# A change to a kernel

A Trainium2 kernel in Tile for eight cores. Each change is traced through the code before it is run; then its result is given, and at the end why.

## The inputs

From the reference program:

~~~python
D_MODEL = 1024
BATCH = 1
SEQ = 512
DEPTH = 1
CHUNK = 64
MIX_WIDTH = D_MODEL
CONV_W = MIX_WIDTH // 2
LRU_W = MIX_WIDTH - CONV_W
N_CONV_HEADS = 8
N_LRU_HEADS = 8
CONV_HD = CONV_W // N_CONV_HEADS
LRU_HD = LRU_W // N_LRU_HEADS
SHORT_CONV_K = 3
LRU_CONV_K = 4
LRU_C = 8.0
N_IN = 3 * CONV_W + 2 * LRU_W
PEER_HEADS = 8
PEER_TOPK = 16
N_KEYS = 128
N_EXPERTS = N_KEYS * N_KEYS
PEER_DK = 128
PEER_DK_HALF = PEER_DK // 2
PEER_BLOCK = 128
EPS = 1e-6
kernel_name = "hybrid_conv_rglru_peer_adaln_block"
_drawn_inputs = setup_float32
def setup_float32(seed: int = 0) -> dict:
    key = jax.random.key(0)
    ks = jax.random.split(key, 24)
    f32 = jnp.float32
    L = DEPTH
    def nrm(k, shape, scale):
        return jax.random.normal(k, shape, f32) * scale
    a8 = jax.random.uniform(ks[13], (L, N_LRU_HEADS, LRU_HD), f32, 0.9, 0.999)
    a_base = a8 ** (1.0 / LRU_C)
    lru_lambda = jnp.log(a_base) - jnp.log1p(-a_base)
    return {
        "x": nrm(ks[0], (BATCH, SEQ, D_MODEL), 1.0),
        "c": nrm(ks[1], (BATCH, D_MODEL), 1.0),
        "w_ada": nrm(ks[2], (L, D_MODEL, 6 * D_MODEL), 0.5 * D_MODEL ** -0.5),
        "b_ada": nrm(ks[3], (L, 6 * D_MODEL), 0.02),
        "norm1_g": 1.0 + nrm(ks[4], (L, D_MODEL), 0.02),
        "w_in": nrm(ks[5], (L, D_MODEL, N_IN), D_MODEL ** -0.5),
        "conv_a_w": nrm(ks[6], (L, SHORT_CONV_K, CONV_W), SHORT_CONV_K ** -0.5),
        "conv_b_w": nrm(ks[7], (L, LRU_CONV_K, LRU_W), LRU_CONV_K ** -0.5),
        "conv_b_b": nrm(ks[8], (L, LRU_W), 0.02),
        "w_r": nrm(ks[9], (L, N_LRU_HEADS, LRU_HD, LRU_HD), LRU_HD ** -0.5),
        "b_r": nrm(ks[10], (L, N_LRU_HEADS, LRU_HD), 0.02),
        "w_i": nrm(ks[11], (L, N_LRU_HEADS, LRU_HD, LRU_HD), LRU_HD ** -0.5),
        "b_i": nrm(ks[12], (L, N_LRU_HEADS, LRU_HD), 0.02),
        "lru_lambda": lru_lambda,
        "gn_a": 1.0 + nrm(ks[14], (L, CONV_W), 0.02),
        "gn_b": 1.0 + nrm(ks[15], (L, LRU_W), 0.02),
        "w_out": nrm(ks[16], (L, MIX_WIDTH, D_MODEL), MIX_WIDTH ** -0.5),
        "norm2_g": 1.0 + nrm(ks[17], (L, D_MODEL), 0.02),
        "w_q": nrm(ks[18], (L, D_MODEL, PEER_HEADS * PEER_DK), D_MODEL ** -0.5),
        "sub_keys": nrm(ks[19], (L, PEER_HEADS, 2, N_KEYS, PEER_DK_HALF), PEER_DK_HALF ** -0.5),
        "expert_u": nrm(ks[20], (L, N_EXPERTS, D_MODEL), D_MODEL ** -0.5),
        "expert_v": nrm(ks[21], (L, N_EXPERTS, D_MODEL), PEER_HEADS ** -0.5),
        "final_g": 1.0 + nrm(ks[22], (D_MODEL,), 0.02),
    }
def setup_float32(seed=0):
    import zlib
    import numpy as np
    out = dict(_drawn_inputs(seed))
    spreads = {}
    factors = {'norm1_g': 5.495,
     'conv_b_b': 3.281,
     'b_r': 53.912,
     'b_i': 48.931,
     'gn_a': 22.112,
     'gn_b': 53.321,
     'norm2_g': 29.417,
     'final_g': 22.299}
    for name, (base, spread) in spreads.items():
        noise = np.random.default_rng([zlib.crc32(name.encode()), seed]).standard_normal(out[name].shape)
        drawn = base * np.exp(spread * noise) if base else spread * noise
        out[name] = __import__('jax').numpy.asarray(drawn.astype(out[name].dtype))
    for name, factor in factors.items():
        out[name] = (out[name] * factor).astype(out[name].dtype)
    return out
def setup_inputs():
    return {k: jnp.asarray(v).astype(jnp.bfloat16) for k, v in setup_float32(0).items()}
~~~

## The kernel

This version passes the check below. Parts that the changes do not touch are left out, as marked.

~~~python
from concourse import mybir
import concourse.bass as bass
from concourse.masks import make_identity
ALL = ("core_a", "core_b", "hbm")
GROUPS = [list(range(8))]
BF = mybir.dt.bfloat16
HF = mybir.dt.float16
F32 = mybir.dt.float32
I32 = mybir.dt.int32
ACT = mybir.ActivationFunctionType
OP = mybir.AluOpType
AX = mybir.AxisListType
EPS = 1e-6
NEG = -3.0e38
def input_shard_spec():
    return {
        "w_ada": (None, None, ALL),
        "b_ada": (None, ALL),
        "conv_a_w": (None, None, ALL),
        "conv_b_w": (None, None, ALL),
        "conv_b_b": (None, ALL),
        "w_r": (None, ALL, None, None),
# ... lines 23 to 29 left out
def kernel(tc, ins, outs):
    nc = tc.nc
    V, S, T, G = nc.vector, nc.scalar, nc.tensor, nc.gpsimd
    def coll(dst, src, stream=None, **kw):
        with tc.collective(replica_groups=GROUPS, shared_outs=[dst], sems=1, stream=stream) as cc:
            (r,) = cc.sems
            inc = cc.remote_dma_broadcast_einops(dst, src, remote_sem=r, **kw)
            cc.wait_inc(r, inc, acquire=[dst])
    pid = nc.sync.partition_id()
    with tc.sbuf_pool(name="const", bufs=1) as cp, \
# ... lines 40 to 42 left out
        def pa(shape, dt):
            return pp.tile(shape, dt, tag="a", bufs=2, name="psa")
        def pb(shape, dt):
            return pp.tile(shape, dt, tag="b", bufs=2, name="psb")
        def pc(shape, dt):
            return pp.tile(shape, dt, tag="c", bufs=4, name="psc")
        def pu2(shape, dt):
            return pp.tile(shape, dt, tag="u", bufs=2, name="psu")
        idf = cp.tile([128, 128], F32, name="idf")
        make_identity(nc, idf[:])
        with tc.sbuf_pool(name="front", bufs=1) as fp:
            crow = fp.tile([9, 128], BF, name="crow")
# ... lines 55 to 57 left out
            rowsA = fp.tile([32, 128], BF, name="rowsA")
            V.memset(rowsA[:], 0.0)
            rowsB = fp.tile([16, 128], BF, name="rowsB")
            wri = fp.tile([128, 2, 64], BF, name="wri")
            cbr = fp.tile([128, 64], BF, name="cbr")
            fgrow = cp.tile([8, 128], BF, name="fgrow")
# ... lines 64 to 80 left out
            def depend(late, early):
                tc.add_manual_dep(late.ins, early.ins.name,
                                  mybir.DependencyInfo(mybir.DependencyClass.Sync, mybir.DependencyReason.DATA), reason="throttle")
            def bulk(out, in_, window=5):
                d = nc.sync.dma_start(out=out, in_=in_)
                for gd in gates_on:
                    depend(d, gd)
                if len(queue) >= window:
                    tc.add_manual_dep(d.ins, queue[-window].ins.name,
                                      mybir.DependencyInfo(mybir.DependencyClass.Sync, mybir.DependencyReason.DATA), reason="throttle")
                queue.append(d)
                return d
            xt = fp.tile([128, 4, 1024], BF, name="xt")
            def loadx(lo):
                for tt in lo:
                    bulk(xt[:, tt, :], ins["x"][0, tt * 128:(tt + 1) * 128, :])
            wada = wp.tile([128, 8, 768], BF, tag="w16", bufs=2, name="wada")
            for k in range(8):
                bulk(wada[:, k, :], ins["w_ada"][0, k * 128:(k + 1) * 128, :])
            win = fp.tile([128, 8, 5, 64], BF, name="win")
            secs = (1, 3, 2, 4, 0)
            def loadw(slot):
                bulk(win[:, :, slot, :], ins["w_in"][0, :, bass.ds(pid * 64 + secs[slot] * 512, 64)].rearrange("(k p) c -> p k c", p=128))
# ... lines 104 to 106 left out
            def uvtile(nm):
                return wp.tile([128, 1024], BF, tag="uv", bufs=16, name=nm)
            us = []
            xown = fp.tile([128, 2, 256], BF, name="xown")
            def loadu(n, win_=5):
                for i in range(len(us), n):
                    u = uvtile("u")
                    bulk(u[:], ins["expert_u"][0, i * 128:(i + 1) * 128, :], win_)
                    us.append(u)
            keys = fp.tile([128, 4, 2, 2, 64], BF, name="keys")
            wq = wp.tile([128, 8, 1024], BF, tag="w16", bufs=2, name="wq")
            def loadug(lo, hi, gate):
                for i in range(lo, hi):
                    u = uvtile("u")
                    depend(bulk(u[:], ins["expert_u"][0, i * 128:(i + 1) * 128, :], 3), gate)
                    us.append(u)
            def loadwq(lo, hi, gate):
                for k in range(lo, hi):
                    d = bulk(wq[:, k, :], ins["w_q"][0, k * 128:(k + 1) * 128, :], 3)
                    depend(d, gate)
            idh = cp.tile([128, 128], HF, name="idh")
            idb = cp.tile([128, 128], BF, name="idb")
            epst = cp.tile([128, 1], F32, name="epst")
            V.memset(epst[:], EPS)
            dum = cp.tile([128, 1], F32, name="dum")
            def preload(fn):
                S.activation(dum[:], epst[:], fn)
            preload(ACT.Tanh)
            ones = cp.tile([128, 256], BF, name="ones")
            V.memset(ones[:], 1.0)
            qpad = cp.tile([128, 8, 2, 64], HF, name="qpad")
            V.memset(qpad[:], 0.0)
            cin = fp.tile([128, 515], HF, name="cin")
            L = slice(64, 128)
            C = slice(0, 64)
            V.memset(cin[L, 0:3], 0.0)
            cina = fp.tile([128, 514], HF, name="cina")
# ... lines 144 to 146 left out
            id2 = cp.tile([128, 64], BF, name="id2")
            id4 = cp.tile([128, 32], F32, name="id4")
            pair = cp.tile([128, 4, 32], F32, name="pair")
# ... lines 150 to 153 left out
            def warm(n, tag="u"):
                pw = (pc if tag == "c" else pu2)([128, 256], F32)
                for _ in range(2 * n):
                    T.matmul(pw[:], ones[:, 0:128], ones[:], start=True, stop=True)
# ... lines 158 to 160 left out
            ch = fp.tile([128, 8], F32, name="ch")
            V.tensor_scalar(ch[:], cT[:, 0:8], 0.5, None, OP.mult)
            cth = fp.tile([128, 8], F32, name="cth")
            S.activation(cth[:], cT[:, 0:8], ACT.Tanh, scale=0.5)
            lam = fp.tile([128, 1], F32, name="lam")[L, :]
            V.tensor_copy(lam, cT[L, 8:9])
            sm = fp.tile([128, 10], F32, name="sm")
            V.tensor_scalar(sm[L, 0:1], lam, -1.0, None, OP.mult)
            V.tensor_tensor(sm[L, 1:2], sm[L, 0:1], lam, OP.max)
            cact = fp.tile([128, 8], HF, name="cact")
# ... lines 171 to 175 left out
            mhalf = cp.tile([128, 1], F32, name="mhalf")
# ... lines 177 to 179 left out
            par = cp.tile([128, 32], F32, name="par")
# ... lines 181 to 189 left out
            cbh = fp.tile([128, 1], BF, name="cbh")
# ... lines 191 to 194 left out
            hb = fp.tile([128, 2], F32, name="hb")
            V.tensor_tensor(hb[L, :], hbp[L, :], par[L, 15:17], OP.add)
            V.tensor_scalar(hb[L, :], hb[L, :], 0.5, None, OP.mult)
            wg = fp.tile([128, 4, 2, 64], HF, name="wg")
            dg = fp.tile([128, 4, 64], HF, name="dg")
            da = fp.tile([128, 3, 64], HF, name="da")
            for t in range(4):
                V.tensor_scalar(wg[L, t, :, :], wri[L, :, :], par[L, 17 + t:18 + t], None, OP.mult)
            ss = fp.tile([128, 4], F32, name="ss")
            xn = xt[:].bitcast(HF)
            rs = fp.tile([128, 4], F32, name="rs")
            xnT = fp.tile([128, 8, 512], HF, name="xnT")
            def xsq(tt, eng):
                junk = fp.tile([128, 1024], BF, tag="junk", bufs=2, name="junk")
                if eng is S:
                    S.activation(junk[:], xt[:, tt, :], ACT.Square, accum_out=ss[:, tt:tt + 1])
                else:
                    V.scalar_tensor_tensor(junk[:], xt[:, tt, :], 1.0, xt[:, tt, :], OP.mult, OP.mult, accum_out=ss[:, tt:tt + 1])
            def xscale(tt, r):
                V.tensor_scalar(xn[:, tt, :], xt[:, tt, :], r, None, OP.mult)
            def xtr(tt):
                pt = pc([128, 8, 128], HF)
                for dt in range(8):
                    T.transpose(pt[:, dt, :], xn[:, tt, dt * 128:(dt + 1) * 128], idh[:])
                return pt
            def xev(tt, pt, eng):
                if eng is S:
                    S.activation(xnT[:, :, tt * 128:(tt + 1) * 128], pt[:], ACT.Copy)
                else:
                    V.tensor_copy(xnT[:, :, tt * 128:(tt + 1) * 128], pt[:])
# ... lines 225 to 229 left out
            adaown = fp.tile([128, 6], F32, name="adaown")
            gada = V.tensor_tensor(adaown[:], ps[:], par[:, 0:6], OP.add)
            ada = cp.tile([128, 8, 6], F32, name="ada")
# ... lines 233 to 235 left out
            par2 = cp.tile([128, 16], F32, name="par2")
# ... lines 237 to 252 left out
            wout = wp.tile([128, 8, 1024], BF, tag="w16", bufs=2, name="wout")
# ... lines 254 to 268 left out
            UT = wp.tile([128, 8, 2048], BF, name="UT")
            ucount = [0]
            pend = []
            def ut(tag=None, mid=None):
                i = ucount[0]
                ucount[0] += 1
                pt = (pc if tag == "c" else pu2)([128, 8, 128], BF)
                for dt in range(8):
                    if mid and dt == 6:
                        mid()
                    T.transpose(pt[:, dt, :], us[i][:, dt * 128:(dt + 1) * 128], idb[:])
                pend.append((i, pt))
            def uc(eng):
                i, pt = pend.pop(0)
                if eng is S:
                    S.activation(UT[:, :, i * 128:(i + 1) * 128], pt[:], ACT.Copy)
                else:
                    V.tensor_copy(UT[:, :, i * 128:(i + 1) * 128], pt[:])
            rlast = [None]
            def rsqrt(nm, src, scale, n):
                w = fp.tile([128, 2, n], F32, tag="rw" + nm, bufs=1, name="rw" + nm)
                V.tensor_scalar(w[:, 0, :], src, scale, EPS, OP.mult, OP.add)
                rlast[0] = G.tensor_tensor(w[:, 1, :], w[:, 0, :], mhalf[:].to_broadcast([128, n]), OP.pow)
                return w[:, 1, :]
            act = wp.tile([128, 16, 8, 4, 16], BF, name="act")
            umm = []
            ust = {}
            def uone(h, i):
                n = i % 2
                if n == 0:
                    ust[0] = pc([128, 2, 256], F32)
                pu = ust[0]
                while ucount[0] < min(16, i + 3):
                    ut()
                    uc(S)
                for dt in range(8):
                    mm = T.matmul(pu[:, n, :], UT[:, dt, i * 128:(i + 1) * 128], H[:, h, :, dt, :], start=(dt == 0), stop=(dt == 7))
                umm.append(mm)
                if n == 1:
                    S.activation(act[:, i - 1:i + 1, :, 2 * h:2 * h + 2, :].rearrange("p i r t q -> p i r (t q)"),
                                 pu[:].rearrange("p i (r t) -> p i r t", r=8), ACT.Gelu)
            def uphase(h, lo, hi):
                for i in range(2 * lo, 2 * hi):
                    uone(h, i)
            A1 = cp.tile([128, 8], F32, name="A1")
            V.scalar_tensor_tensor(A1[:], sc1, 1.0, par[:, 6:14], OP.add, OP.mult)
            sh1h = cp.tile([128, 8], HF, name="sh1h")
            wins = fp.tile([128, 8, 5, 64], HF, name="wins")
            V.tensor_copy(sh1h[:], sh1)
            A2 = cp.tile([128, 8], F32, name="A2")
            V.scalar_tensor_tensor(A2[:], sc2, 1.0, par2[:, 0:8], OP.add, OP.mult)
            def wscale(lo):
                for k in range(8):
                    if lo and k in (1, 4, 7):
                        S.activation(wins[:, k, lo:lo + 2, :], win[:, k, lo:lo + 2, :], ACT.Copy, scale=A1[:, k:k + 1])
                    else:
                        V.tensor_scalar(wins[:, k, lo:lo + 2, :], win[:, k, lo:lo + 2, :], A1[:, k:k + 1], None, OP.mult)
            zbp = pa([128, 4], F32)
            def zbias(c, m, w):
                for k in range(8):
                    T.matmul(zbp[0:m, c:c + 1], w(k), sh1h[:, k:k + 1], start=(k == 0), stop=(k == 7))
            zbias(0, 128, lambda k: win[:, k, 0:2, :].rearrange("p a b -> p (a b)"))
            warm(3)
            xev(0, pt0, S)
            wscale(0)
            zb = fp.tile([128, 4], F32, name="zb")
            xev(1, pt1, V)
            V.tensor_copy(zb[:, 0:1], zbp[:, 0:1])
            for t in range(4):
                V.tensor_scalar(dg[L, t, :], idf[L, 64:128], par[L, 17 + t:18 + t], None, OP.mult)
            wscale(2)
            for k in range(8):
                gw = G.tensor_scalar(wins[:, k, 4, :], win[:, k, 4, :], A1[:, k:k + 1], None, OP.mult)
            HS = (slice(0, 256), slice(256, 512))
            def ft(nm, dt=F32, shape=(128, 512)):
                return fp.tile(list(shape), dt, name=nm)
            Z = slice(0, 256)
            av, th, tr, ti, gr, gp, gt, iu, m2, gc = (ft(nm, F32, (128, 256)) for nm in ("av", "th", "tr", "ti", "gr", "gp", "gt", "iu", "m2", "gc"))
            hs, Y = ft("hs"), ft("Y")
            z3s = gc
            yr = ft("yr", HF)
            yn = ft("yn", HF)
            g1b = ft("g1b", F32, (128, 256))
            def zmm(h, lo):
                z = pc([128, 256], F32)
                for k in range(8):
                    T.matmul(z[:], wins[:, k, lo:lo + 2, :].rearrange("p a b -> p (a b)"), xnT[:, k, HS[h]], start=(k == 0), stop=(k == 7))
                return z
            def gates_mm(h):
                ri = pc([128, 2, 256], F32)
                for w in range(2):
                    for t in range(4):
                        T.matmul(ri[L, w, :], wg[L, t, w, :], cin[L, 256 * h + t:256 * h + t + 256], start=(t == 0), stop=(t == 3))
                xp = pa([128, 256], F32)
                for t in range(4):
                    T.matmul(xp[L, :], dg[L, t, :], cin[L, 256 * h + t:256 * h + t + 256], start=(t == 0), stop=False)
                T.matmul(xp[L, :], cbr[64:65, :], ones[64:65, :], start=False, stop=True)
                return ri, xp
            def ga_tr(h, ri):
                S.activation(tr[L, Z], ri[L, 0, :], ACT.Tanh, scale=0.5, bias=hb[L, 0:1])
                S.activation(ti[L, Z], ri[L, 1, :], ACT.Tanh, scale=0.5, bias=hb[L, 1:2])
            def ga_av(h):
                S.activation(av[L, Z], tr[L, Z], ACT.Exp, scale=sn, bias=sn)
                S.activation(th[L, Z], tr[L, Z], ACT.Tanh, scale=sp, bias=sp)
            def ga_gt(h):
                S.activation(gt[L, Z], gp[L, Z], ACT.Tanh, scale=0.7978845608028654 * 0.044715)
            def gate_dve(h, xp):
                V.scalar_tensor_tensor(iu[L, Z], ti[L, Z], 1.0, xp[L, :], OP.add, OP.mult)
                V.tensor_tensor(m2[L, Z], av[L, Z], av[L, Z], OP.mult)
                V.scalar_tensor_tensor(m2[L, Z], m2[L, Z], 1.0, th[L, Z], OP.add, OP.mult)
            def ev_cin(h, z1):
                V.tensor_scalar(cin[L, 3 + 256 * h:259 + 256 * h], z1[L, :], zb[L, 0:1], None, OP.add)
            def ev_gc(h, z1):
                S.activation(gc[C, Z], z1[C, :], ACT.Identity, bias=zb[C, 0:1])
            def ev_gr(h, z2):
                V.tensor_scalar(gr[L, Z], z2[L, :], zb[L, 1:2], None, OP.add)
            def ev_sq(h, z2):
                S.activation(gp[L, Z], z2[L, :], ACT.Square, bias=zb[L, 1:2])
            def ev_gp(h):
                V.scalar_tensor_tensor(gp[L, Z], gp[L, Z], 1.0 / 0.044715, gr[L, Z], OP.add, OP.mult)
            def ev_cina(h, z2):
                V.scalar_tensor_tensor(cina[C, 2 + 256 * h:258 + 256 * h], z2[C, :], zb[C, 1:2], gc[C, Z], OP.add, OP.mult)
            def zcmm(h):
                zc = pc([64, 2, 256], F32)
                for k in range(8):
                    T.matmul(zc[:, 0, :], wins[:, k, 4, :], xnT[:, k, HS[h]], start=(k == 0), stop=(k == 7))
                for t in range(3):
                    T.matmul(zc[:, 1, :], da[C, t, :], cina[C, 256 * h + t:256 * h + t + 256], start=(t == 0), stop=(t == 2))
                return zc
            def ev_gt(h):
                return V.scalar_tensor_tensor(gt[L, Z], gt[L, Z], 1.0, gr[L, Z], OP.add, OP.mult)
            def msqrt(h):
                S.activation(m2[L, Z], m2[L, Z], ACT.Sqrt, scale=0.25)
            def ev_z3(h, zc):
                S.activation(z3s[C, Z], zc[:, 0, :], ACT.Identity, bias=zb[C, 2:3])
            def lru_a(h):
                V.tensor_tensor(iu[L, Z], iu[L, Z], m2[L, Z], OP.mult)
            def lru_s(h):
                V.tensor_tensor_scan(hs[L, HS[h]], av[L, Z], iu[L, Z], 0.0 if h == 0 else hs[L, 255:256], OP.mult, OP.add)
            def lru_b(h, zc):
                V.tensor_tensor(Y[C, HS[h]], zc[:, 1, :], z3s[C, Z], OP.mult)
                V.scalar_tensor_tensor(Y[L, HS[h]], hs[L, HS[h]], 0.5, gt[L, Z], OP.mult, OP.mult)
            def ynorm_a(h):
                yt = pa([128, 256], F32)
                for t in range(2):
                    tt = h * 2 + t
                    T.transpose(yt[:, t * 128:(t + 1) * 128], Y[:, tt * 128:(tt + 1) * 128], idf[:])
                return yt
            def ynorm_s(h, yt):
                ysq = fp.tile([128, 256], F32, tag="ysq", bufs=2, name="ysq")
                S.activation(ysq[:], yt[:], ACT.Square)
                return ysq
            def ynorm_r(h, ysq):
                ys = fp.tile([128, 4], F32, tag="ys", bufs=2, name="ys")
                V.tensor_reduce(out=ys[:], in_=ysq[:].rearrange("p (a b) -> p a b", b=64), axis=AX.X, op=OP.add)
                if h == 0:
                    return rsqrt("y", ys[:], 1.0 / 64, 4)
                S.activation(ys[:], ys[:], ACT.Sqrt, scale=1.0 / 64, bias=epst[:])
                return ys[:]
            def ynorm_b(h, yt, rv):
                if h:
                    V.reciprocal(rv, rv)
                g = V.tensor_tensor(yn[:, HS[h]].rearrange("p (a b) -> p a b", b=64), yt[:].rearrange("p (a b) -> p a b", b=64),
                                    rv.unsqueeze(2).to_broadcast([128, 4, 64]), OP.mult)
                coll(yr[:, HS[h]], yn[:, HS[h]], stream="pf"[h], rearrange="R (S p) f -> S (R p) f", sizes=dict(S=8))
                return g
            x1 = ft("x1", F32, (128, 2, 256))
            h2s = [cp.tile([128, 8, 32], HF, name="h2_%d" % h) for h in range(2)]
            H = wp.tile([128, 2, 8, 8, 32], HF, name="H")
            x1F = cp.tile([128, 4, 128], F32, name="x1F")
            def yback(h):
                yT = pa([128, 2, 8, 16], HF)
                for t in range(2):
                    tt = h * 2 + t
                    T.transpose(yT[:, t, :, :].rearrange("p r q -> p (r q)"), yr[:, tt * 128:(tt + 1) * 128], idh[:])
                yTs = fp.tile([128, 8, 2, 16], HF, name="yTs%d" % h)
                V.tensor_tensor(yTs[:].rearrange("p r t q -> p t r q"), yT[:],
                                par2[:, 8:16].unsqueeze(1).unsqueeze(3).to_broadcast([128, 2, 8, 16]), OP.mult)
                return yTs
            def mix_mm(h, yTs):
                po = pc([128, 256], F32)
                for r in range(8):
                    for qd in range(4):
                        T.matmul(po[qd * 32:(qd + 1) * 32, :], yTs[:, r, :, :].rearrange("p t q -> p (t q)"),
                                 wout[:, r, qd * 256:(qd + 1) * 256], start=(r == 0), stop=(r == 7), skip_group_check=True,
                                 tile_position=(0, qd * 32))
                return po
            def mix_x(h, po):
                V.tensor_tensor(x1[:, h, :], po[:], g1b[:], OP.mult)
                V.tensor_tensor(x1[:, h, :], x1[:, h, :], xown[:, h, :], OP.add)
            def mix_s(h):
                s2 = fp.tile([128, 1], F32, name="s2_%d" % h)
                jk2 = fp.tile([128, 256], BF, tag="jk2", bufs=1, name="jk2")
                S.activation(jk2[:], x1[:, h, :], ACT.Square, accum_out=s2[:])
                return s2
            def norm2(h, s2):
                sps = pa([128, 1], F32)
                T.matmul(sps[:], pair[:].rearrange("p a b -> p (a b)"), s2[:], start=True, stop=True)
                return sps
            def norm2r(h, sps):
                if h == 0:
                    r2 = fp.tile([128, 1], F32, name="r2")
                    S.activation(r2[:], sps[:], ACT.Sqrt, scale=1.0 / 1024, bias=epst[:])
                    V.reciprocal(r2[:], r2[:])
                    return r2[:]
                return rsqrt("n", sps[:], 1.0 / 1024, 1)
            def norm2b(h, r2):
                xn2 = fp.tile([128, 256], HF, tag="xn2", bufs=2, name="xn2")
                V.tensor_scalar(xn2[:], x1[:, h, :], r2, None, OP.mult)
                return xn2
            def h2_t(h, xn2):
                pT = pa([128, 2, 4, 32], HF)
                for j in range(2):
                    T.transpose(pT[:, j, :, :].rearrange("p a b -> p (a b)"), xn2[:, j * 128:(j + 1) * 128], idh[:])
                return pT
            def h2_e(h, pT):
                hv = fp.tile([128, 4, 2, 32], F32, tag="hv", bufs=1, name="hv")
                V.tensor_tensor(hv[:], pT[:].rearrange("p j a b -> p a j b"),
                                A2[:].rearrange("p (a j) -> p a j", j=2).unsqueeze(3).to_broadcast([128, 4, 2, 32]), OP.mult)
                g = V.tensor_tensor(h2s[h][:], hv[:].rearrange("p a j b -> p (a j) b"), sh2.unsqueeze(2).to_broadcast([128, 8, 32]), OP.add)
                coll(H[:, h, :, :, :].rearrange("p r d t -> p r (d t)"), h2s[h][:].rearrange("p d t -> p (d t)"), stream="pf"[h], repeat="R p f -> S p R f")
                return g
            z1a = zmm(0, 0)
            ev_cin(0, z1a)
            ev_gc(0, z1a)
            z2a = zmm(0, 2)
            zbias(1, 128, lambda k: win[:, k, 2:4, :].rearrange("p a b -> p (a b)"))
            zbias(2, 64, lambda k: win[:, k, 4, :])
            xsq(3, S)
            ri0, xp0 = gates_mm(0)
            xsq(2, V)
            V.tensor_copy(zb[:, 1:2], zbp[:, 1:2])
            V.tensor_copy(zb[0:64, 2:3], zbp[0:64, 2:3])
            ev_sq(0, z2a)
            for t in range(1, 4):
                V.tensor_scalar(da[C, t - 1, :], idf[C, 0:64], par[C, 17 + t:18 + t], None, OP.mult)
            ut()
            rsw = rsqrt("x", ss[:, 2:4], 1.0 / 1024, 2)
            rsgate = rlast[0]
            gpid = nc.gpsimd.partition_id()
            def xown_load(hh):
                for qd in range(4):
                    for t2 in range(2):
                        depend(G.dma_start(out=xown[qd * 32 + t2 * 16:qd * 32 + t2 * 16 + 16, hh, :],
                                    in_=ins["x"][0, bass.ds(gpid * 16 + (hh * 2 + t2) * 128, 16), qd * 256:(qd + 1) * 256]), rsgate)
            xown_load(0)
            ev_gr(0, z2a)
            ev_gp(0)
            ev_cina(0, z2a)
            ga_tr(0, ri0)
            ga_av(0)
            ga_gt(0)
            xscale(2, rsw[:, 0:1])
            xscale(3, rsw[:, 1:2])
            zc0 = zcmm(0)
            pt2 = xtr(2)
            pt3 = xtr(3)
            gate_dve(0, xp0)
            ev_gt(0)
            uc(V)
            xev(2, pt2, V)
            msqrt(0)
            ev_z3(0, zc0)
            xev(3, pt3, S)
            preload(ACT.Tanh)
            ut()
            ut()
            gps = pc([128, 256], F32)
            def g1_mm(j):
                for qd in range(4):
                    T.matmul(gps[qd * 32:(qd + 1) * 32, j * 128:(j + 1) * 128], g1c[:, qd * 2 + j:qd * 2 + j + 1].to_broadcast([128, 32]),
                             idf[:], start=True, stop=True, skip_group_check=True, tile_position=(0, qd * 32))
            g1_mm(0)
            z1b = zmm(1, 0)
            g1_mm(1)
            S.activation(g1b[:], gps[:], ACT.Copy)
            lru_a(0)
            lru_s(0)
            lru_b(0, zc0)
            yt0 = ynorm_a(0)
            z2b = zmm(1, 2)
            uc(V)
            ev_cin(1, z1b)
            ysq0 = ynorm_s(0, yt0)
            ev_gc(1, z1b)
            rv0 = ynorm_r(0, ysq0)
            uc(V)
            ri1, xp1 = gates_mm(1)
            ev_gr(1, z2b)
            ev_sq(1, z2b)
            gy0 = ynorm_b(0, yt0, rv0)
            ev_gp(1)
            ev_cina(1, z2b)
            ga_tr(1, ri1)
            ga_av(1)
            ga_gt(1)
            zc1 = zcmm(1)
            loadug(8, 13, gy0)
            gate_dve(1, xp1)
            rsgate = ev_gt(1)
            xown_load(1)
            yT0 = yback(0)
            msqrt(1)
            ev_z3(1, zc1)
            ut()
            uc(S)
            lru_a(1)
            po0 = mix_mm(0, yT0)
            keyT = cp.tile([128, 8, 128], BF, name="keyT")
            kp = pc([128, 8, 128], BF)
            kv = keys[:].rearrange("n a c h d -> n (a c) (h d)")
            for s in range(8):
                T.transpose(kp[:, s, :], kv[:, s, :], idb[:])
            ut()
            mix_x(0, po0)
            s20 = mix_s(0)
            lru_s(1)
            V.tensor_tensor(Y[C, HS[1]], zc1[:, 1, :], z3s[C, Z], OP.mult)
            nm = []
            ut("c", lambda: nm.append(norm2(0, s20)))
            r20 = norm2r(0, nm[0])
            ut()
            xn20 = norm2b(0, r20)
            uc(S)
            V.scalar_tensor_tensor(Y[L, HS[1]], hs[L, HS[1]], 0.5, gt[L, Z], OP.mult, OP.mult)
            pT0 = h2_t(0, xn20)
            ut("c")
            yt1 = ynorm_a(1)
            gh0 = h2_e(0, pT0)
            uc(S)
            ysq1 = ynorm_s(1, yt1)
            ut()
            rv1 = ynorm_r(1, ysq1)
            ut("c")
            uc(V)
            uc(S)
            ut("c")
            gy1 = ynorm_b(1, yt1, rv1)
            loadwq(0, 8, gy1)
            uc(V)
            S.activation(keyT[:], kp[:], ACT.Copy)
            preload(ACT.Gelu)
            uone(0, 0)
            uc(V)
            ut()
            uc(V)
            uc(S)
            yT1 = yback(1)
            uone(0, 1)
            po1 = mix_mm(1, yT1)
            mix_x(1, po1)
            s21 = mix_s(1)
            ut()
            uone(0, 2)
            uc(V)
            sps1 = norm2(1, s21)
            r21 = norm2r(1, sps1)
            uone(0, 3)
            xn21 = norm2b(1, r21)
            pT1 = h2_t(1, xn21)
            gh1 = h2_e(1, pT1)
            loadug(13, 16, gh1)
            uone(0, 4)
            blk = cp.tile([128, 8, 16], F32, name="blk")
            oneh8 = cp.tile([8, 8, 16], F32, name="oneh8")
            gFs = cp.tile([128, 2, 128], F32, name="gFs")
            g2row = cp.tile([8, 128], F32, name="g2row")
            fgr = cp.tile([8, 128], F32, name="fgr")
            iotan = cp.tile([128, 128], I32, name="iotan")
            G.iota(iotan[:], pattern=[[1, 128]], base=0, channel_multiplier=0)
            iotab = cp.tile([128, 128], BF, name="iotab")
            iotax = cp.tile([128, 16, 64], BF, name="iotax")
            G.tensor_copy(iotax[:], iotan[:, 0:16].unsqueeze(2).to_broadcast([128, 16, 64]))
            code = cp.tile([128, 54], I32, name="code")
            G.iota(code[:, 0:16], pattern=[[1, 16]], base=0, channel_multiplier=0)
            G.iota(code[:, 16:24], pattern=[[1, 8]], base=16, channel_multiplier=0)
            G.iota(code[:, 24:34], pattern=[[16, 2], [1, 5]], base=32, channel_multiplier=0)
            G.iota(code[:, 34:46], pattern=[[16, 4], [1, 3]], base=64, channel_multiplier=0)
            G.iota(code[:, 46:54], pattern=[[16, 8]], base=128, channel_multiplier=0)
            selw = cp.tile([128, 240], BF, name="selw")
            G.memset(selw[:], 0.0)
            mask2 = cp.tile([128, 2], BF, name="mask2")
            G.memset(mask2[:], 0.0)
            G.memset(mask2[0:64, 0:1], 1.0)
            G.memset(mask2[64:128, 1:2], 1.0)
            qps = [pa([128, 8, 64], F32) for _ in range(2)]
            for k in range(8):
                for hh in range(2):
                    for h in range(2):
                        c0 = hh * 64 + h * 32
                        T.matmul(qps[hh][c0:c0 + 32, :, :].rearrange("p a b -> p (a b)"), h2s[h][:, k, :], wq[:, k, hh * 512:(hh + 1) * 512],
                                 start=(k == 0), stop=(k == 7), skip_group_check=True, tile_position=(0, c0))
            V.tensor_copy(iotab[:], iotan[:])
            V.tensor_copy(qpad[0:64, :, 0, :], qps[0][0:64, :, :])
            S.activation(qpad[64:128, :, 1, :], qps[1][64:128, :, :], ACT.Copy)
            uone(0, 5)
            qTs = [pa([128, 4, 128], HF) for _ in range(2)]
            for s in range(8):
                T.transpose(qTs[s // 4][:, s % 4, :], qpad[:, s, :, :].rearrange("p a b -> p (a b)"), idh[:])
            qbd = cp.tile([128, 8, 128], HF, name="qbd")
            V.tensor_copy(qbd[:, 0:4, :], qTs[0][:])
            V.tensor_copy(qbd[:, 4:8, :], qTs[1][:])
            uone(0, 6)
        with tc.sbuf_pool(name="back", bufs=1, reuse_waits="tile") as bp:
            vs = []
            vdma = []
            for i in range(16):
                v = uvtile("v")
                d = nc.sync.dma_start(out=v[:], in_=ins["expert_v"][0, i * 128:(i + 1) * 128, :])
                if i == 0:
                    depend(d, umm[0])
                vs.append(v)
                vdma.append(d)
            pk = bp.tile([128, 8, 128], F32, name="pk")
            for half in range(2):
                sc = pa([128, 4, 128], F32)
                for s4 in range(4):
                    s = half * 4 + s4
                    T.matmul(sc[:, s4, :], qbd[:, s, :], keyT[:, s, :], start=True, stop=True)
                V.scalar_tensor_tensor(pk[:, half * 4:half * 4 + 4, :].bitcast(I32), sc[:].bitcast(I32), ~0x7F,
                                       iotan[:].unsqueeze(1).to_broadcast([128, 4, 128]), OP.bitwise_and, OP.bitwise_or)
            top = bp.tile([128, 8, 16], F32, name="top")
            def topk(dst, src, shape, tag, segs):
                for s0 in range(0, segs, 2):
                    tmp = {}
                    for s in (s0, s0 + 1):
                        V.max(dst[:, s, 0:8], src[:, s, :])
                    for s in (s0, s0 + 1):
                        tmp[s] = bp.tile(shape, F32, tag=tag, bufs=2, name=tag)
                        V.match_replace(tmp[s][:], dst[:, s, 0:8], src[:, s, :], NEG)
                    for s in (s0, s0 + 1):
                        V.max(dst[:, s, 8:16], tmp[s][:])
            topk(top, pk, [128, 128], "pk2", 8)
            tv = bp.tile([128, 4, 2, 16], F32, name="tv")
            V.tensor_scalar(tv[:].bitcast(I32).rearrange("p a b c -> p (a b c)"), top[:].bitcast(I32).rearrange("p a b -> p (a b)"), ~0x7F, None, OP.bitwise_and)
            tii = bp.tile([128, 128], I32, name="tii")
            V.tensor_scalar(tii[:], top[:].bitcast(I32).rearrange("p a b -> p (a b)"), 0x7F, None, OP.bitwise_and)
            tib = bp.tile([128, 4, 2, 16], BF, name="tib")
            V.tensor_copy(tib[:].rearrange("p a b c -> p (a b c)"), tii[:])
            tibt = bp.tile([128, 16, 128], BF, tag="oa", bufs=2, name="tibt")
            tibx = tibt[:].rearrange("p a b -> p (a b)").rearrange("p (w r s) -> p w r s", w=2, r=16)
            cand = bp.tile([128, 4, 54], F32, name="cand")
            va, vb = tv[:, :, 0, :], tv[:, :, 1, :]
            V.tensor_tensor(cand[:, :, 0:16], vb, va[:, :, 0:1].to_broadcast([128, 4, 16]), OP.add)
            V.tensor_tensor(cand[:, :, 16:24], vb[:, :, 0:8], va[:, :, 1:2].to_broadcast([128, 4, 8]), OP.add)
            V.tensor_tensor(cand[:, :, 24:34].rearrange("p a (r q) -> p a r q", q=5), vb[:, :, 0:5].unsqueeze(2).to_broadcast([128, 4, 2, 5]),
                            va[:, :, 2:4].unsqueeze(3).to_broadcast([128, 4, 2, 5]), OP.add)
            V.tensor_tensor(cand[:, :, 34:46].rearrange("p a (r q) -> p a r q", q=3), vb[:, :, 0:3].unsqueeze(2).to_broadcast([128, 4, 4, 3]),
                            va[:, :, 4:8].unsqueeze(3).to_broadcast([128, 4, 4, 3]), OP.add)
            V.tensor_tensor(cand[:, :, 46:54], va[:, :, 8:16], vb[:, :, 0:1].to_broadcast([128, 4, 8]), OP.add)
            cpk = bp.tile([128, 4, 54], F32, name="cpk")
            V.scalar_tensor_tensor(cpk[:].bitcast(I32), cand[:].bitcast(I32), ~0xFF,
                                   code[:].unsqueeze(1).to_broadcast([128, 4, 54]), OP.bitwise_and, OP.bitwise_or)
            best = bp.tile([128, 4, 16], F32, name="best")
            topk(best, cpk, [128, 54], "cpk2", 4)
            bi = best[:].bitcast(I32).rearrange("p a b -> p (a b)")
            bv = bp.tile([128, 4, 16], F32, name="bv")
            V.tensor_scalar(bv[:].bitcast(I32).rearrange("p a b -> p (a b)"), bi, ~0xFF, None, OP.bitwise_and)
            be = bp.tile([128, 4, 16], F32, name="be")
            V.tensor_tensor(be[:], bv[:], bv[:, :, 0:1].to_broadcast([128, 4, 16]), OP.subtract)
            uone(0, 7)
            uone(0, 8)
            uone(0, 9)
            uone(0, 10)
            uone(0, 11)
            uone(0, 12)
            for w in range(1):
                S.activation(tibx[:, w, :, :].rearrange("p r (a s) -> p a r s", a=4),
                             tib[:, :, w, :].unsqueeze(3).to_broadcast([128, 4, 16, 16]), ACT.Copy)
            uone(0, 13)
            for w in range(1, 2):
                S.activation(tibx[:, w, :, :].rearrange("p r (a s) -> p a r s", a=4),
                             tib[:, :, w, :].unsqueeze(3).to_broadcast([128, 4, 16, 16]), ACT.Copy)
            S.activation(be[:], be[:], ACT.Exp)
            val = bp.tile([128, 3, 64], BF, name="val")
            rq = bp.tile([128, 2, 64], I32, name="rq")
            V.tensor_scalar(rq[:, 0, :], bi, 4, 15, OP.logical_shift_right, OP.bitwise_and)
            V.tensor_scalar(rq[:, 1, :], bi, 15, None, OP.bitwise_and)
            rqb = bp.tile([128, 2, 64], BF, name="rqb")
            V.tensor_copy(rqb[:], rq[:])
            oht = bp.tile([128, 16, 128], BF, tag="ob", bufs=2, name="oht")
            ohv = oht[:].rearrange("p a b -> p (a b)").rearrange("p (w r s) -> p w r s", w=2, r=16)
            ohs = [ohv[:, w, :, :] for w in range(2)]
            for w in range(2):
                V.tensor_tensor(ohs[w], rqb[:, w, :].unsqueeze(1).to_broadcast([128, 16, 64]), iotax[:], OP.is_equal)
            for w in range(2):
                V.tensor_tensor(ohs[w], ohs[w], tibx[:, w, :, :], OP.mult)
            with nc.allow_low_precision("one-hot sums are exact"):
                for w in range(2):
                    for n in (8, 4, 2):
                        V.tensor_tensor(ohs[w][:, 0:n, :], ohs[w][:, 0:n, :], ohs[w][:, n:2 * n, :], OP.add)
                    V.tensor_tensor(val[:, w, :], ohs[w][:, 0, :], ohs[w][:, 1, :], OP.add)
            bs = bp.tile([128, 4], F32, name="bs")
            V.tensor_reduce(out=bs[:], in_=be[:], axis=AX.X, op=OP.add)
            V.reciprocal(bs[:], bs[:])
            V.tensor_tensor(val[:, 2, :].rearrange("p (a b) -> p a b", a=4), be[:], bs[:].unsqueeze(2).to_broadcast([128, 4, 16]), OP.mult)
            vpad = bp.tile([128, 3, 2, 64], BF, name="vpad")
            for w in range(3):
                V.tensor_tensor(vpad[:, w, :, :], val[:, w, :].unsqueeze(1).to_broadcast([128, 2, 64]),
                                mask2[:].unsqueeze(2).to_broadcast([128, 2, 64]), OP.mult)
            uphase(0, 7, 8)
            uphase(1, 0, 2)
            uone(1, 4)
            sp3 = pa([128, 3, 64], F32)
            for w in range(3):
                T.matmul(sp3[:, w, :], vpad[:, w, :, :].rearrange("p a b -> p (a b)"), id2[:], start=True, stop=True)
            sel = bp.tile([128, 3, 64], F32, name="sel")
            V.tensor_copy(sel[:], sp3[:])
            selb = bp.tile([128, 64], BF, name="selb")
            V.tensor_copy(selb[:], sel[:, 1, :])
            GGs = [None] * 4
            gst = {}
            def onehots(tt):
                oa = bp.tile([128, 16, 128], BF, tag="oa", bufs=2, name="oa")
                ob = bp.tile([128, 16, 128], BF, tag="ob", bufs=2, name="ob")
                gs = bp.tile([128, 8, 16, 16], BF, tag="gs", bufs=2, name="gs")
                gst[tt] = (oa, ob, gs)
                for q8 in range(2):
                    t0 = tt * 16 + q8 * 8
                    if not (tt == 0 and q8 == 0):
                        G.tensor_tensor(ob[:, q8 * 8:(q8 + 1) * 8, :], iotab[:].unsqueeze(1).to_broadcast([128, 8, 128]),
                                        selb[:, t0:t0 + 8].unsqueeze(2).to_broadcast([128, 8, 128]), OP.subtract)
            def gates(tt, q4):
                oa, ob, gs = gst[tt]
                if tt == 0 and q4 < 2:
                    for p in range(q4 * 4, q4 * 4 + 4):
                        V.tensor_scalar(ob[:, p, :], iotab[:], sel[:, 1, p:p + 1], None, OP.is_equal)
                elif q4 % 2 == 0:
                    o8 = ob[:, q4 * 4:q4 * 4 + 8, :]
                    V.tensor_scalar(o8, o8, 0.0, None, OP.is_equal)
                pg = pu2([128, 4, 128], F32)
                for q in range(4):
                    p = q4 * 4 + q
                    t = tt * 16 + p
                    V.tensor_scalar(oa[:, p, :], iotab[:], sel[:, 0, t:t + 1], sel[:, 2, t:t + 1], OP.is_equal, OP.mult)
                    T.matmul(pg[:, q, :], ob[:, p, :], oa[:, p, :], start=True, stop=True)
                dst = gs[:, :, :, q4 * 4:(q4 + 1) * 4].rearrange("p s i q -> p q (s i)")
                S.activation(dst, pg[:], ACT.Copy)
                if q4 == 3:
                    GG = bp.tile([128, 8, 16, 16], BF, tag="GG", bufs=2, name="GG")
                    coll(GG[:].rearrange("p r i q -> p r (i q)"), gs[:].rearrange("p r i q -> p r (i q)"), rearrange="R p S f -> S p R f")
                    GGs[tt] = GG
            onehots(0)
            uone(1, 5)
            uone(1, 6)
# ... lines 814 to 828 left out
            T.transpose(fps[:], g2c, idf[:])
            S.activation(g2row[:], fps[:], ACT.Copy)
            g2h = cp.tile([8, 128], BF, name="g2h")
            S.activation(g2h[:], fps[:], ACT.Copy)
            g2d = nc.dram_tensor("g2d", [8, 128], BF)
            g2w = nc.sync.dma_start(out=g2d[:, :], in_=g2h[:])
            g2b = bp.tile([128, 1024], BF, name="g2b")
            depend(nc.sync.dma_start(out=g2b[:], in_=g2d[:, :].flatten().unsqueeze(0).to_broadcast([128, 1024])), g2w)
            S.activation(fgr[:], fgrow[:], ACT.Copy)
            uone(1, 13)
            gF = pc([128, 2, 128], F32)
            T.matmul(gF[:, 0, :], oneh8[:].rearrange("a b c -> a (b c)"), g2row[:], start=True, stop=True)
            T.matmul(gF[:, 1, :], oneh8[:].rearrange("a b c -> a (b c)"), fgr[:], start=True, stop=True)
            S.activation(gFs[:], gF[:], ACT.Copy)
            for h in range(2):
                for j in range(8):
# ... lines 845 to 854 left out
            def mkcoef(tt):
                coef = bp.tile([128, 16, 8, 16], BF, tag="coef", bufs=2, name="coef")
                V.tensor_tensor(coef[:], act[:, :, :, tt, :], GGs[tt][:].rearrange("p r i q -> p i r q"), OP.mult)
                return coef
            prts = {}
            fst = {}
            def fin_x(tt):
                pf = pa([128, 128], F32)
                T.matmul(pf[:], idf[:], x1F[:, tt, :], start=True, stop=False, skip_group_check=True)
                fst[tt] = pf
            def fin_a(tt):
# ... lines 866 to 874 left out
                else:
                    xf = bp.tile([128, 128], F32, tag="xf", bufs=2, name="xf")
                    V.tensor_tensor(xf[:], pf[:], gFs[:, 0, :], OP.mult)
                    V.tensor_tensor(xf[:], xf[:], x1F[:, tt, :], OP.add)
                jk = bp.tile([128, 128], F32, tag="jk", bufs=2, name="jk")
                sf = bp.tile([128, 1], F32, tag="sf", bufs=2, name="sf")
                fo = S.activation(jk[:], xf[:], ACT.Square, accum_out=sf[:])
                fst[tt] = (xf, sf, fo)
            def fin_b(tt):
# ... lines 884 to 886 left out
                rf = bp.tile([128, 1], F32, tag="rf", bufs=2, name="rf")
                S.activation(rf[:], pr[:], ACT.Sqrt, scale=1.0 / 1024, bias=epst[:])
                V.reciprocal(rf[:], rf[:])
                of = bp.tile([128, 128], BF, tag="of", bufs=2, name="of")
                fo = V.scalar_tensor_tensor(of[:], xf[:], rf[:], gFs[:, 1, :], OP.mult, OP.mult)
                og = bp.tile([128, 1024], BF, tag="og", bufs=2, name="og")
# ... lines 893 to 896 left out
            def fin_o(tt):
                return nc.sync.dma_start(out=outs[0][0, tt * 128:(tt + 1) * 128, :], in_=ogs[tt][:])
            def send(part, pv, hf):
                c = slice(hf * 512, hf * 512 + 512)
                (V.tensor_copy if hf == 0 else (lambda o, i_: S.activation(o, i_, ACT.Copy)))(part[:, c], pv[hf][:])
            def mmv(dst, coef, i, c0, c1):
                T.matmul(dst, coef[:, i, :, :].rearrange("p r q -> p (r q)"), vs[i][:, c0:c1], start=(i == 0), stop=(i == 15))
            coef = mkcoef(0)
            for tt in range(3):
                pv = [pc([128, 512], F32) for _ in range(2)]
                part = bp.tile([128, 1024], BF, tag="part", bufs=2, name="part")
                prt = bp.tile([128, 1024], BF, tag="prt", bufs=2, name="prt")
# ... lines 909 to 928 left out
            part = bp.tile([128, 1024], BF, tag="part", bufs=2, name="part")
            prt = bp.tile([128, 1024], BF, tag="prt", bufs=2, name="prt")
# ... lines 931 to 947 left out
~~~

## The check

Each version is built for the chip and then run in the instruction-level simulator with its race detector on. The run must end, and the outputs must be finite and agree with the reference within bounds. A version can fail by a data race, a semaphore race, a deadlock, NaN or inf, wrong values, a read of memory that it has not written, or a refusal by the build. The simulator fills memory that was never written with NaN and refuses most reads of bytes that still belong to an earlier tile. Tile gives a tile its slot at its first write; tiles of one tag take their slots in the order in which the code first writes them, while other ready work may be reordered; a deadlock over slots is found when the kernel is built.

## Change 1, to the kernel above

~~~diff
--- before.py
+++ after.py
@@ -525,13 +525,11 @@
             pt3 = xtr(3)
             gate_dve(0, xp0)
             ev_gt(0)
-            uc(V)
             xev(2, pt2, V)
             msqrt(0)
             ev_z3(0, zc0)
             xev(3, pt3, S)
             preload(ACT.Tanh)
-            ut()
             ut()
             gps = pc([128, 256], F32)
             def g1_mm(j):
@@ -540,18 +538,19 @@
                              idf[:], start=True, stop=True, skip_group_check=True, tile_position=(0, qd * 32))
             g1_mm(0)
             z1b = zmm(1, 0)
-            g1_mm(1)
-            S.activation(g1b[:], gps[:], ACT.Copy)
             lru_a(0)
             lru_s(0)
             lru_b(0, zc0)
+            uc(V)
             yt0 = ynorm_a(0)
             z2b = zmm(1, 2)
-            uc(V)
+            g1_mm(1)
             ev_cin(1, z1b)
             ysq0 = ynorm_s(0, yt0)
             ev_gc(1, z1b)
+            S.activation(g1b[:], gps[:], ACT.Copy)
             rv0 = ynorm_r(0, ysq0)
+            ut()
             uc(V)
             ri1, xp1 = gates_mm(1)
             ev_gr(1, z2b)
@@ -591,8 +590,8 @@
             xn20 = norm2b(0, r20)
             uc(S)
             V.scalar_tensor_tensor(Y[L, HS[1]], hs[L, HS[1]], 0.5, gt[L, Z], OP.mult, OP.mult)
+            ut("c")
             pT0 = h2_t(0, xn20)
-            ut("c")
             yt1 = ynorm_a(1)
             gh0 = h2_e(0, pT0)
             uc(S)
@@ -603,6 +602,7 @@
             uc(V)
             uc(S)
             ut("c")
+            ut()
             gy1 = ynorm_b(1, yt1, rv1)
             loadwq(0, 8, gy1)
             uc(V)
@@ -610,7 +610,6 @@
             preload(ACT.Gelu)
             uone(0, 0)
             uc(V)
-            ut()
             uc(V)
             uc(S)
             yT1 = yback(1)
~~~

### Trace

1. Hunks, in order.
 - Hunk 1: drops `uc(V)` after `ev_gt(0)` and one of the two `ut()` before `gps`. Touches tag "u" (2 slots), `pend`, `UT`.
 - Hunk 2: moves `g1_mm(1)` after `z2b` and the `g1b` copy after `ev_gc(1, z1b)` (`gps`, tag "c"); moves `uc(V)` from after `z2b` to before `ynorm_a(0)`; adds `ut()` before the next `uc(V)`.
 - Hunk 3: `ut("c")` now comes before `h2_t`.
 - Hunk 4: adds `ut()` after the last `ut("c")`.
 - Hunk 5: drops the `ut()` after `uone(0, 0)`.

2. `gps` move. Half j=0 is written before `z1b`, half j=1 after `z2b`, each by `start=True, stop=True` matmuls on its own 128 columns. On the Trainium skill's PSUM page, `first_mm` clears only bits, not data, so half 0 survives. The copy to `g1b` still follows both halves in the code, and `g1b` is first read in `mix_x(0, po0)`. Tag "c" order is zc0, pt2, pt3, gps, z1b, z2b, ri1, zc1. With four slots, z1b needs one of the slots of zc0, pt2 and pt3; zc0's is freed by `lru_b(0, zc0)`, which does not need z1b. zc1 can take gps's slot, freed by the `g1b` copy, which needs only g1_mm(1). No cycle.

3. `pend` by hand, new code.
 - `ut` 0, `ut` 1: [0,1], two u slots.
 - `uc` 0, `ut` 2 (takes 0's slot), `uc` 1: [2]. The old code stood at [] here.
 - After `ev_z3(1, zc1)`: `ut` 3, `uc` 2: [3].
 - After the `kp` transposes: `ut` 4: [3,4].
 - `ut("c")` 5, `ut()` 6: [3,4,5c,6].

4. Three u tiles pending, two slots: does `ut` 6 hang? It needs tile 3's slot. Tile 3's only reader is the `uc(S)` after `xn20`, later in the code, but its only data need is the transposes of block 3. Nothing it reads comes from tile 6, and the blocked write is on another engine than this `uc(S)`. The intervening `norm2r` Sqrt on the same engine needs norm2's matmul, issued inside `ut` 5, also ahead of 6. No dependency cycle appears.

5. Continue.
 - `uc(S)` 3 → [4,5c,6]; `ut("c")` 7 → [4,5c,6,7c]; `uc(S)` 4 → [5c,6,7c].
 - `ut()` 8, `ut("c")` 9 → [5c,6,7c,8,9c]; `uc(V)` 5, `uc(S)` 6 → [7c,8,9c].
 - `ut("c")` 10, `ut()` 11 → [7c,8,9c,10c,11].
 - `uc(V)` 7; after `uone(0, 0)`: `uc(V)` 8, `uc(V)` 9, `uc(S)` 10 → [11].
 - After `mix_s(1)`: `ut()` 12 → [11,12]; `uc(V)` 11 → [12], `ucount` 13.

 Tag "c" here: kp, 5, 7, 9, then 10 reuses a slot freed by a copy that needs only its own transposes. Indices reach 12 and `loadug(8, 13, gy0)` has already appended `us[8..12]`, so every index exists.

6. Does the leftover entry get drained? The only later printed calls are in `uone`: `while ucount[0] < min(16, i + 3): ut(); uc(S)`.
 - i=10: 13 < 13 is false, no trip.
 - i=11: 13 < 14, `ut` 13, `uc` 12 → [13]; matmul reads block 11, copied.
 - i=12: `ut` 14, `uc` 13 → [14]; block 12 was copied at i=11.
 - i=13: `ut` 15, `uc` 14 → [15].
 - i=14: 16 < 16 is false; block 14 was copied.
 - i=15: no trip; the matmul reads `UT[:, dt, 1920:2048]`, the columns that only `uc` for block 15 would write.

 Tally before the first `uone` refill: old 13 `ut`, 13 `uc`; new 13 `ut`, 12 `uc`. One copy is gone for good.

7. Could the omitted lines write block 15? `uphase(0, 7, 8)` runs i=14 and 15 before lines 814 to 828, so a copy there comes after the read. In the passing code `pend` is empty by then, so an unmatched `uc` there would pop an empty list. `UT` has no other printed writer.

8. Remaining: hunk 3's swap puts block 7 on the tensor queue before `pT0`. It touches tag "c" while `pT0` uses tag "a", so no operand changes.

9. Forecast. The moves are sound and no slot cycle is visible. On every schedule, `uone(0, 15)` multiplies a 128-column slice of `UT` that nothing has written, each with `H`, so unwritten bytes are read (NaN there would follow through Gelu into `act`). The read itself is met first; the NaN is its consequence.

Verdict before the run: it reads memory that it has not written, or goes out of bounds (chance of passing: 3 in 100).

### Result

The version read memory that it had not written, or went out of bounds.

~~~text
concourse.bass_interp.WorkerFailure: Worker process crashed during simulation: 1 (exit code 1), 2 (exit code 1), 3 (exit code 1), 4 (exit code 1), 5 (exit code 1), 6 (exit code 1), 7 (exit code 1), 8 (exit code 1)
Worker 1 raised RuntimeError: Attempt to read data for sbuf tensor UT_385 (id: 59) accessed memory that's uninitialized
(The other workers' errors are in this exception's `raised`, and on stderr.)
~~~

## Trying a fix

Step 6 of the trace found it: 13 `ut` against 12 `uc` leave block 15 in `pend`, so `uone(0, 15)` reads an unwritten slice, worker 1's uninitialized `UT_385`. Hunk 1's dropped `uc(V)` needs a counterpart; beside `rv0` it keeps the later schedule.

~~~diff
--- before.py
+++ after.py
@@ -553,4 +553,5 @@
             ut()
             uc(V)
+            uc(V)
             ri1, xp1 = gates_mm(1)
             ev_gr(1, z2b)
~~~

Blocks 1 and 2 are now both copied before `gates_mm(1)`, so `pend` is empty there as in the passing kernel. Before the refills 13 `ut` meet 13 `uc`, and the three refills copy blocks 13 to 15. No pop meets an empty list. Near `gy1` only blocks 8 and 11 hold the two u slots. The moved `gps` half may still hide a fault that the earlier stop concealed, but its operands and order look sound. Chance of passing: 91 in 100.

The patched version passed the check.

The run confirms that one more `uc(V)` before `gates_mm(1)` completes the drain; the patched version was not run on a chip. It cures the fault and keeps every hunk of the change. Given up is only the extra tile that stayed pending from there on. A `uc` at another printed place before the refills, with `pend` not empty, would also restore the count. No hunk was tested alone.

## Why change 1 failed

The deciding rule comes from the code: each pending tile needs its own `uc` before its columns of `UT` are read, and every refill in `uone` adds one `ut` and one `uc`, so it can never make up a missing copy. Before the change, `pend` was empty when the refills began, so each refill copied its own block. The message names the tensor but no instruction; the matmul of `uone(0, 15)` is likely the reader. A chip would be harmed too (not run): leftover bytes would feed `act`.

The trace in hindsight. The forecast was right. Step 6 decided it, by running the refill loop at i = 10 to 15; its tally recounts correctly, as do the lists of steps 3 and 5.

Step 2 is false in "needs only g1_mm(1)": the copy reads `gps[:]`, so it needs `g1_mm(0)` as well. The conclusion of no cycle stands, since `g1_mm(0)` comes earlier.

Step 4's doubt, a third "u" tile pending on two slots, is settled for the build: the simulation started, so no slot cycle was found. The patched version has no such third tile: its extra `uc(V)` empties `pend` before tile 3. Step 7 touched left-out lines, but the printed order suffices.

To carry over. When a change moves, adds or drops calls that fill or drain a first-in-first-out list, count both kinds over the whole kernel and run the final refill loop to see whether every entry is drained before its consumer reads.
